# A change to a kernel

A Trainium2 kernel in Tile. Each change is traced through the code before it is run; then its result is given, and at the end why.

## The inputs

From the reference program:

~~~python
D_MODEL = 1024
BATCH = 1
SEQ = 256
DEPTH = 4
DEC_BATCH = 1
DEC_SEQ = 64
PAST_LEN = 512
CHUNK = 64
N_META = 16
N_MIXERS = 4
EXPAND = 2
E_WIDTH = EXPAND * D_MODEL
EPS = 1e-6
A_HEADS = 16
A_DK = E_WIDTH // A_HEADS
A_DV = E_WIDTH // A_HEADS
A_BLOCK = 16
B_WIDTH = E_WIDTH
B_BLOCKS = 8
B_BS = B_WIDTH // B_BLOCKS
B_CONV = 4
B_C = 8.0
C_HEADS = 16
C_NOPE = 128
C_ROPE = 64
C_V = E_WIDTH // C_HEADS
C_Q_LORA = 512
C_KV_LORA = 256
C_SCALE = (C_NOPE + C_ROPE) ** -0.5
ROPE_BASE = 10000.0
Q_BLOCK = 128
PAD_CHUNK = 2 ** 30
D_WIDTH = E_WIDTH
D_CONV = 31
NL_A = (DEPTH + 3) // 4
NL_B = (DEPTH + 2) // 4
NL_C = (DEPTH + 1) // 4
NL_D = DEPTH // 4
kernel_name = "hybrid_streaming_encoder_step"
F32 = jnp.float32
~~~

The reference program's inputs, by name, type and shape:

~~~text
x_prompt: float32 [1, 256, 1024]
x_sample: float32 [1, 64, 1024]
state_hgrn: float32 [1, 1, 16, 128, 128]
state_rglru_h: float32 [1, 1, 2048]
state_rglru_conv: float32 [1, 1, 3, 2048]
cache_mla_latent: float32 [1, 1, 528, 256]
cache_mla_rope: float32 [1, 1, 528, 64]
state_conformer_conv: float32 [1, 1, 30, 2048]
meta_tokens: float32 [16, 1024]
norm_pre: float32 [4, 1024]
norm_post: float32 [4, 1024]
a_w_in: float32 [1, 1024, 8192]
a_lb_logits: float32 [2, 2048]
a_norm_g: float32 [1, 128]
a_w_out: float32 [1, 2048, 1024]
b_w_in: float32 [1, 1024, 4096]
b_conv_w: float32 [1, 4, 2048]
b_conv_b: float32 [1, 2048]
b_wa: float32 [1, 8, 256, 256]
b_ba: float32 [1, 2048]
b_wx: float32 [1, 8, 256, 256]
b_bx: float32 [1, 2048]
b_lambda: float32 [1, 2048]
b_w_out: float32 [1, 2048, 1024]
c_w_in: float32 [1, 1024, 2880]
c_q_norm: float32 [1, 512]
c_kv_norm: float32 [1, 256]
c_w_uq: float32 [1, 512, 3072]
c_w_uk: float32 [1, 256, 2048]
c_w_uv: float32 [1, 256, 2048]
c_w_out: float32 [1, 2048, 1024]
d_w_in: float32 [1, 1024, 6144]
d_conv_w: float32 [1, 31, 2048]
d_conv_b: float32 [1, 2048]
d_ln_g: float32 [1, 2048]
d_ln_b: float32 [1, 2048]
d_w_out: float32 [1, 2048, 1024]
~~~

## The kernel

This version passes the check below. Parts that the changes do not touch are left out, as marked.

~~~python
import math
from contextlib import ExitStack
import numpy as np
import concourse.bacc as bacc
import concourse.bass as bass
import concourse.tile as tile
from concourse import mybir
F32 = mybir.dt.float32
F32R = mybir.dt.float32r
I32 = mybir.dt.int32
AF = mybir.ActivationFunctionType
OP = mybir.AluOpType
AX = mybir.AxisListType.X
PSUM = bass.MemoryType.PSUM
D = 1024
E = 2048
NS = 64
NP = 272
NT = NS + NP
NMETA = 16
NCACHE = 528
KD = D // 128
KE = E // 128
EPS = 1e-6
C_SCALE = 192.0 ** -0.5
DTAP = 31
PE_TAPS = 8
POOL_TAPS = 6
LN_SET = "natural_log_exp_and_others"
MPAR = {"a": 2, "b": 4, "c": 2, "d": 4}
VEC = {}
_n = 0
for _name, _w in (("npre", 32), ("npost", 32), ("lb0", 16), ("lb1", 16), ("ang", 1), ("bcw", 64), ("bcb", 16),
                  ("ba", 16), ("bx", 16), ("lam", 16), ("h0", 16), ("cqn", 4), ("ckn", 2), ("dcw", DTAP * 16),
                  ("dcb", 16), ("dlg", 16), ("dlb", 16), ("m0", 1), ("m1", 1)):
    VEC[_name] = (_n, _w)
    _n += _w
NVEC = _n
def out_groups(layer):
    mp = MPAR[layer]
    kg = 1024 // (128 * mp)
    return [(layer + "o1", i, 1024) for i in range(KE // kg)] + [(layer + "o2", m, 1024) for m in range(2 * mp, 16)]
def layer_groups(layer):
# ... lines 44 to 47 left out
    elif layer == "b":
        for n in range(8):
# ... lines 50 to 52 left out
            if n < 6:
                g += [("bg", 2 * n, 1024), ("bg", 2 * n + 1, 1024)]
        g += [("bg", j, 1024) for j in (12, 13, 14)] + [("bw", 7, 1024), ("bg", 15, 1024)]
    elif layer == "c":
        g += [("cq", i, 1024) for i in range(4)] + [("ck", i, 1024) for i in range(2)] + [("cp", 0, 1024)]
        ng = iter(range(16))
        cg = lambda n=1: [("cg", next(ng), 1024) for _ in range(n)]
        g += cg(4)
        g += [("cun", 0, 1024), ("cup", 0, 512), ("cuk", 0, 1024), ("cuv", 0, 1024)]
        for p in range(8):
            g += cg()
            g += [("cun", p + 1, 1024), ("cup", p + 1, 512)] if p < 7 else cg()
            if p % 2 and p < 7:
                g += [("cuk", (p + 1) // 2, 1024), ("cuv", (p + 1) // 2, 1024)]
            elif p in (0, 2, 4):
                g += cg()
    else:
        for j in range(16):
            g += [("db", j, 1024), ("da", j, 1024)]
            if 3 <= j < 13:
                g += [("dg", j - 3, 1024)]
        g += [("dg", j, 1024) for j in range(10, 16)]
    return g + out_groups(layer)
def all_groups(layers):
    return [x for l in layers for x in layer_groups(l)]
def _kxm(w, c0, n):
    k = w.shape[0] // 128
    return w[:, c0:c0 + n].reshape(k, 128, n).transpose(1, 0, 2)
# ... lines 81 to 108 left out
def _cols(a):
    a = np.asarray(a)
    n, c = a.shape
    return a.reshape(n, c // 128, 128).transpose(2, 0, 1).reshape(128, -1)
# ... lines 113 to 161 left out
OUTS = {"y": (128, KD, NT), "hg": (2, 128, 16, 128), "rh": (128, 2, 16), "rc": (128, 2, 16, 3), "lat": (128, 2, NT),
# ... lines 163 to 176 left out
class Weights:
    STAGE, SPLIT = 3, 5
    def __init__(self, tc, ctx, dram, groups):
        self.nc = tc.nc
        self.groups = groups
        self.off = np.cumsum([0] + [128 * n for _, _, n in groups])
        self.dram = dram
        self.stage = ctx.enter_context(tc.tile_pool(name="wstage", bufs=self.STAGE))
        self.split = ctx.enter_context(tc.tile_pool(name="wsplit", bufs=self.SPLIT))
        self.raw, self.parts = {}, {}
        self.nd = self.ns = self.cur = 0
    def dma(self, limit):
        while self.nd < min(limit, len(self.groups)):
            i = self.nd
            n = self.groups[i][2]
            t = self.stage.tile([128, 1024], F32, name="wraw")
            self.nc.sync.dma_start(t[:, :n], self.dram[int(self.off[i]):int(self.off[i + 1])].rearrange("(p n) -> p n", p=128))
            self.raw[i] = t
            self.nd += 1
    def tick(self):
        self.step()
        if self.ns - self.cur < 2:
            self.step()
    def step(self, lead=SPLIT - 2):
        i = self.ns
        if i < len(self.groups) and i <= self.cur + lead:
            self.dma(i + 1)
            n = self.groups[i][2]
            hi = self.split.tile([128, 1024], F32R, name="whi")
            lo = self.split.tile([128, 1024], F32R, name="wlo")
# ... lines 207 to 213 left out
    def second(self, i):
        if i in self.raw:
            hi, lo = self.parts[i]
            n = self.groups[i][2]
            self.nc.vector.tensor_tensor(lo[:, :n], self.raw.pop(i)[:, :n], hi[:, :n].bitcast(F32), op=OP.subtract)
    def get(self, name, idx):
        i = self.cur
        assert self.groups[i][:2] == (name, idx), (self.groups[i], name, idx)
        while self.ns <= i:
            self.step()
        self.second(i)
        self.cur += 1
        return self.parts.pop(i)
class Trunk:
    def __init__(self, tc, ctx, d, layers):
        self.tc, self.ctx, self.d, self.layers = tc, ctx, d, layers
        nc = self.nc = tc.nc
        self.V, self.A, self.G, self.PE = nc.vector, nc.scalar, nc.gpsimd, nc.tensor
        c = self.const = ctx.enter_context(tc.tile_pool(name="const", bufs=1))
        self.x = c.tile([128, KD, NT], F32, name="x")
        self.vec = c.tile([128, NVEC], F32, name="vec")
        self.ident = c.tile([128, 128], F32, name="ident")
        self.ones = c.tile([128, 128], F32, name="ones")
        self.eps = c.tile([128, 1], F32, name="eps")
        self.uh = c.tile([128, KD, NT], F32R, name="uh")
        self.ul = c.tile([128, KD, NT], F32R, name="ul")
        self.nrm = ctx.enter_context(tc.tile_pool(name="nrm", bufs=2))
        self.w = Weights(tc, ctx, d["wts"], all_groups(layers))
    def start(self):
        nc = self.nc
        for k in range(KD):
            nc.sync.dma_start(self.x[:, k], self.d["x0"][:, k])
        self.w.dma(Weights.STAGE)
        nc.scalar.dma_start(self.vec[:, :64], self.d["vec"][:, :64])
        nc.scalar.dma_start(self.vec[:, 64:], self.d["vec"][:, 64:])
        nc.scalar.dma_start(self.ident, self.d["k_ident"])
        self.V.memset(self.ones, 1.0)
        self.V.memset(self.eps, EPS)
    def col(self, name, i=0, n=1):
        o, _ = VEC[name]
        return self.vec[:, o + i:o + i + n]
    def pool(self, st, name, bufs, space=None):
        kw = {} if space is None else {"space": space}
        return st.enter_context(self.tc.tile_pool(name=name, bufs=bufs, reuse_waits="tile", **kw))
    def mm(self, out, l, r, start=True, stop=True):
        self.PE.matmul(out, l, r, start=start, stop=stop)
    def mm3(self, out, wh, wl, xh, xl, start, stop):
        self.mm(out, wh, xh, start, False)
        self.mm(out, wh, xl, False, False)
        self.mm(out, wl, xh, False, stop)
    def in_tile(self, name, idx):
        if self.early:
            self.w.tick()
            return self.early.pop((name, idx))
        if self.head is not None:
            self.open_psum()
        wh, wl = self.w.get(name, idx)
        out = self.acc()
        h = wh.rearrange("p (k c) -> p k c", k=KD)
        l = wl.rearrange("p (k c) -> p k c", k=KD)
        for k in range(KD):
            self.mm3(out[:, :NT], h[:, k], l[:, k], self.uh[:, k], self.ul[:, k], k == 0, k == KD - 1)
        self.w.tick()
        return out[:, :NT]
    def split(self, hi, lo, src):
        self.A.activation(hi, src, AF.Copy)
        self.V.tensor_tensor(lo, src, hi.bitcast(F32), op=OP.subtract)
    def rstd(self, ss, n, pool=None, name="rstd"):
        l = self.nrm.tile([128, NT], F32, name="lnss", bufs=1)
        r = (pool or self.nrm).tile([128, NT], F32, name=name)
        self.A.activation(l, ss, AF.Ln, scale=1.0 / n, bias=self.eps)
        self.A.activation(r, l, AF.Exp, scale=-0.5)
        return r
    def og_alloc(self, pool):
        self.oh = pool.tile([128, KE, NT], F32R, name="oh")
        self.ol = pool.tile([128, KE, NT], F32R, name="ol")
    def first_norm(self):
# ... lines 291 to 293 left out
        ss = hp.tile([128, 512], F32, name="hss")
        nc.scalar.preload_act_table_set(LN_SET)
        for k in range(KD):
            sq = self.nrm.tile([128, NT], F32, name="sq")
# ... lines 298 to 305 left out
    def first_tiles(self, i, r, upd):
        names = [g[:2] for g in layer_groups("abcd"[i])[:4]]
        hp = self.pool(self.head, "head4", 1, PSUM)
        accs = [hp.tile([128, 512], F32, name=f"hacc{j}") for j in range(4)]
# ... lines 310 to 312 left out
        for k in range(KD):
            u = self.nrm.tile([128, NT], F32, name="u32")
# ... lines 315 to 324 left out
        self.early = {n: a[:, :NT] for n, a in zip(names, accs)}
    def open_psum(self):
        assert not self.early
        self.head.close()
        self.head = None
        self.psum = ExitStack()
        self.psum_pools(self.psum)
    def outproj(self, i, layer, ready, close):
        nc, mp = self.nc, MPAR[layer]
        V, A, G = self.V, self.A, self.G
# ... lines 335 to 350 left out
        with ExitStack() as st:
            bp = self.pool(st, "bnd", 1)
            yg = bp.tile([128, KD, NT], F32, name="yg")
            sums = {n: bp.tile([128, NT], F32, name="sum" + n) for n in ("s" if last else "spqx")}
            tail = {}
            def add(n, m, t):
                if m == 7:
                    tail[n] = t
                elif m:
                    V.tensor_tensor(sums[n], sums[n], t, op=OP.add)
            def new(n, m):
                return sums[n] if m == 0 else bp.tile([128, NT], F32, name="sq" + n)
# ... lines 363 to 376 left out
            def xsq(m):
                q = new("x", m)
                A.activation(q, self.x[:, m], AF.Square)
                add("x", m, q)
# ... lines 381 to 385 left out
            S = {n: ps.tile([128, 512], F32, name="S" + n)[:, :NT] for n in "sqpx"}
            if last:
                S = {"s": S["s"]}
            pa = self.pool(pst, "bnd_a", 4, PSUM)
            todo = list(range(8))
            for m in range(mp, 8):
                acc = pa.tile([128, 512], F32, name="bacc")
# ... lines 393 to 416 left out
            if not last:
                t = bp.tile([128, NT], F32, name="sst")
# ... lines 419 to 423 left out
            def upd(k):
                t = bp.tile([128, NT], F32, name="xt")
                V.tensor_tensor(t, yg[:, k], r, op=OP.mult)
                V.tensor_tensor(self.x[:, k], self.x[:, k], t, op=OP.add)
# ... lines 428 to 435 left out
    def layer_a(self, i):
        nc, tc, V, A, G = self.nc, self.tc, self.V, self.A, self.G
        with ExitStack() as st0:
# ... lines 439 to 444 left out
            def psum_pools(ps):
                pacc = self.pool(ps, "a_acc", 2, PSUM)
                pp["p"] = self.pool(ps, "a_p", 2, PSUM)
                self.acc = lambda: pacc.tile([128, 512], F32, name="acc")
            self.psum_pools = psum_pools
            bank = lambda n: pp["p"].tile([128, 512], F32, name=n)
            scan = cp.tile([128, 704], F32, name="scan")
            tri = cp.tile([128, 128], I32, name="tri")
            nc.scalar.dma_start(scan, self.d["k_scan"])
            nc.scalar.dma_start(tri, self.d["k_tri"])
            c0, c1, n1 = (cp.tile([128, 16], F32, name=n) for n in ("c0", "c1", "n1"))
            mx, e0, e1 = (cp.tile([128, 16], F32, name=n) for n in ("lmx", "e0", "e1"))
# ... lines 457 to 467 left out
            th = cp.tile([128, 704], F32, name="th")
            sq = cp.tile([128, 704], F32, name="sqq")
            vv = cp.tile([128, 800], F32, name="vv")
            kc = cp.tile([128, 800], F32, name="kc")
            ats = [cp.tile([128, NT], F32, name=f"ats{j}") for j in range(2)]
# ... lines 473 to 480 left out
            U = {}
            def bl(t):
                return t[:, :704].rearrange("p (h b c) -> p h b c", h=2, c=32)
            def pr(z, o):
                return z[:, :, o:10:2]
            def scaled(out, z, f):
                V.tensor_tensor(out, z, f.unsqueeze(3).to_broadcast(list(z.shape)), op=OP.mult)
            def g_log(u):
                nc.scalar.preload_act_table_set(LN_SET)
                lf = w1.tile([128, 704], F32, name="lf")
# ... lines 491 to 494 left out
                kk = w1.tile([128, 704], F32, name="kk")
# ... lines 496 to 500 left out
            def g_scan(u):
                s = U[u]
                lf = s["lf"]
                cum = w1.tile([128, 704], F32, name="cum")
# ... lines 505 to 508 left out
                ek = w1.tile([128, 704], F32, name="ek")
                M = wk.tile([128, 2, 11], F32, name="M")
# ... lines 511 to 514 left out
            def g_small(u):
                s = U[u]
                M = s["M"]
                R, Dd, q2, k2, qf, kf = (wk.tile([128, 2, 11], F32, name=n) for n in ("R", "Dd", "q2", "k2", "qf", "kf"))
                pd = wk.tile([128, 2, 5], F32, name="pd")
                dc = wk.tile([128, 2], F32, name="dc")
# ... lines 521 to 537 left out
            def g_q(u):
                s = U[u]
                qt, kt = s["eq"], s["kk"]
                V.tensor_tensor(qt, sq, s["eq"], op=OP.mult)
                V.tensor_tensor(kt, kt, s["ek"], op=OP.mult)
                qc = wk.tile([128, 704], F32, name="qc")
                scaled(bl(kc), bl(kt), s["kf"])
                s.update(qt=qt, kt=kt, qc=qc)
            def g_k(u):
                s = U[u]
                qt, kt = s["qt"], s["kt"]
                q3, k3 = (w1.tile([128, 2, 5, 32], F32, name=n) for n in ("q3", "k3"))
                scaled(k3, bl(kt)[:, :, 0:10:2], pr(s["R"], 0))
                scaled(q3, bl(qt)[:, :, 1:10:2], pr(s["M"], 1))
                q6, k6 = (w1.tile([128, 2, 2, 64], F32, name=n) for n in ("q6", "k6"))
# ... lines 553 to 558 left out
            CH = ((0, 64), (64, 128), (192, 128), (320, 16))
            def tr(u, t, z, name):
                tp = bank("x")
                for n, (c, _) in enumerate(CH):
                    self.PE.transpose(tp[:, 128 * n:128 * n + 128], z[:, 352 * t + c:352 * t + c + 128], self.ident)
                o = w1.tile([128, 4, 128], F32, name=f"{name}{t}")
                A.activation(o.rearrange("p a b -> p (a b)"), tp, AF.Copy)
                U[u][name, t] = o
# ... lines 567 to 587 left out
            def upd(u, t):
# ... lines 589 to 593 left out
                sc = w1.tile([128, 2, 128], F32, name=f"sc{t}")
# ... lines 595 to 602 left out
            def out(u, t):
                s = U[u]
                h = 2 * u + t
                o = bank("o")
                st_ = {0: s["s0"][:, t], 2: s["sc", t][:, 0], 3: s["sc", t][:, 1]}
                for n, (c, w) in enumerate(CH):
                    self.mm(o[:, c:c + w], s["v", t][:w, n], ats[t][:w, c:c + w], True, n == 1)
                    if n != 1:
                        self.mm(o[:, c:c + w], st_[n], s["qc"][:, 352 * t + c:352 * t + c + w], False, True)
                q = wk.tile([128, NT], F32, name="osq")
                A.activation(q, o[:, :NT], AF.Square)
                s["o", t], s["osq", t] = o, q
            def fin(u, t):
                s = U[u]
                h = 2 * u + t
                ss = bank("y")
                self.mm(ss[:, :NT], self.ones, s["osq", t])
                r = self.rstd(ss[:, :NT], 128)
                n = w1.tile([128, NT], F32, name="on")
                V.scalar_tensor_tensor(n, s["o", t][:, :NT], self.col("ang"), r, op0=OP.mult, op1=OP.mult)
                V.tensor_tensor(n, n, s["sg"][:, t], op=OP.mult)
                self.split(self.oh[:, h], self.ol[:, h], n)
            def attend(u):
                return [lambda: (tr(u, 0, vv, "v"), tr(u, 1, vv, "v")),
                        lambda: (att(u, 0), tr(u, 0, kc, "k")),
                        lambda: (att(u, 1), tr(u, 1, kc, "k")),
                        lambda: (upd(u, 0), upd(u, 1)),
                        lambda: (out(u, 0), out(u, 1)),
                        lambda: (fin(u, 0), fin(u, 1))]
            gates = {("f", 1): g_log, ("i", 0): g_scan, ("i", 1): g_small, ("g", 0): g_q, ("g", 1): g_k}
            todo = []
            for u in range(8):
                sg = wk.tile([128, 2, NT], F32, name="sg")
                s0 = wk.tile([128, 2, 128], F32, name="s0")
                nc.sync.dma_start(s0, self.d["hs"][:, 2 * u:2 * u + 2])
                U[u] = {"sg": sg, "s0": s0, "sf": wk.tile([128, 2, 2, 128], F32, name="sf")}
# ... lines 639 to 656 left out
            def ready(k):
                if todo and (k % 2 == 0 or k >= 14):
                    todo.pop(0)()
                while todo and k >= 14:
                    todo.pop(0)()
            self.outproj(i, "a", ready, st.close)
    def layer_b(self, i):
        nc, tc, V, A, G = self.nc, self.tc, self.V, self.A, self.G
        T = 340
        with ExitStack() as st0:
# ... lines 667 to 672 left out
            def psum_pools(ps):
                pacc = self.pool(ps, "b_acc", 4, PSUM)
                pp["g"] = self.pool(ps, "b_gate", 4, PSUM)
                self.acc = lambda: pacc.tile([128, 512], F32, name="acc")
            self.psum_pools = psum_pools
            bh = cp.tile([128, 16, 3], F32, name="bh")
            nc.scalar.dma_start(bh, self.d["bh"])
            rc = cp.tile([128, 2, 16, 3], F32, name="rc")
            rh = cp.tile([128, 2, 16], F32, name="rh")
            ext = [cp.tile([128, 2, T + 4], F32, name=f"ext{j}") for j in range(2)]
# ... lines 683 to 685 left out
            sp4, sn4, ha, hx, t0 = (cp.tile([128, 16], F32, name=n) for n in ("sp4", "sn4", "ha", "hx", "spt"))
# ... lines 687 to 697 left out
            U = {}
            def conv(n, t):
                e = ext[n % 2]
                if t == 0:
                    U[n]["xc"] = wk.tile([128, 2, T], F32, name="xc")
                xc = U[n]["xc"]
                c = 2 * n + t
                V.tensor_scalar(xc[:, t], e[:, t, 0:T], self.col("bcw", c), self.col("bcb", c), op0=OP.mult, op1=OP.add)
                for j in range(1, 4):
                    V.scalar_tensor_tensor(xc[:, t], e[:, t, j:j + T], self.col("bcw", 16 * j + c), xc[:, t],
                                           op0=OP.mult, op1=OP.add)
                G.tensor_copy(rc[:, 0, c], e[:, t, 64:67])
                G.tensor_copy(rc[:, 1, c], e[:, t, 339:342])
            def conv_split(n):
                xh = wk.tile([128, 2, T], F32R, name="xh")
                xl = wk.tile([128, 2, T], F32R, name="xl")
                self.split(xh, xl, U[n]["xc"])
                U[n].update(xh=xh, xl=xl)
            def gate(n):
# ... lines 717 to 720 left out
                tr, ti = (w1.tile([128, 2, T], F32, name=z) for z in ("tr", "ti"))
                for o, b, g in ((tr, ha, 0), (ti, hx, 1)):
                    for t in range(2):
                        a = pp["g"].tile([128, 512], F32, name="gacc")[:, :T]
# ... lines 725 to 730 left out
            def decay(n):
                s = U[n]
                av, tz, w = (w1.tile([128, 2, T], F32, name=z) for z in ("av", "tz", "w"))
                for t in range(2):
                    c = slice(2 * n + t, 2 * n + t + 1)
                    A.activation(av[:, t], s["tr"][:, t], AF.Exp, scale=sn4[:, c], bias=sn4[:, c])
                    A.activation(tz[:, t], s["tr"][:, t], AF.Tanh, scale=sp4[:, c], bias=sp4[:, c])
                G.tensor_tensor(w, av, av, op=OP.mult)
                s.update(av=av, tz=tz, w=w)
            def mult(n):
                s = U[n]
                V.scalar_tensor_tensor(s["ti"], s["ti"], 1.0, s["xc"], op0=OP.add, op1=OP.mult)
                V.scalar_tensor_tensor(s["w"], s["w"], 1.0, s["tz"], op0=OP.add, op1=OP.mult)
            def root(n):
                s = U[n]
                A.activation(s["w"], s["w"], AF.Sqrt)
                G.memset(s["w"][:, :, 67:68], 1.0)
                G.memset(s["av"][:, :, 64:67], 0.0)
                V.scalar_tensor_tensor(s["ti"], s["ti"], 0.5, s["w"], op0=OP.mult, op1=OP.mult)
                G.memset(s["ti"][:, :, 64:67], 0.0)
            def recur(n):
                s = U[n]
                h = w1.tile([128, 2, T], F32, name="h")
                for t in range(2):
                    V.tensor_tensor_scan(h[:, t], s["av"][:, t], s["ti"][:, t], self.col("h0", 2 * n + t), op0=OP.mult, op1=OP.add)
                G.tensor_copy(rh[:, 0, 2 * n:2 * n + 2], h[:, :, 63])
                G.tensor_copy(rh[:, 1, 2 * n:2 * n + 2], h[:, :, 338])
                og = w1.tile([128, 2, NT], F32, name="og")
                V.scalar_tensor_tensor(og[:, :, :NS], h[:, :, :NS], 0.5, s["sg"][:, :, :NS], op0=OP.mult, op1=OP.mult)
                V.scalar_tensor_tensor(og[:, :, NS:], h[:, :, 67:339], 0.5, s["sg"][:, :, NS:], op0=OP.mult, op1=OP.mult)
                z = slice(2 * n, 2 * n + 2)
                self.split(self.oh[:, z], self.ol[:, z], og)
            def gtile(n, t):
                if t == 0:
                    U[n]["sg"] = wk.tile([128, 2, NT], F32, name="sgb", bufs=3)
                a = self.in_tile("bg", 2 * n + t)
                tg = w1.tile([128, NT], F32, name="tg")
                A.activation(tg, a, AF.Tanh, scale=0.5)
                V.scalar_tensor_tensor(U[n]["sg"][:, t], tg, 1.0, a, op0=OP.add, op1=OP.mult)
# ... lines 770 to 801 left out
            def ready(k):
                if steps and (k % 2 == 0 or k >= 12):
                    steps.pop(0)()
                while steps and k >= 14:
                    steps.pop(0)()
            nc.sync.dma_start(self.d["rc"], rc)
            def close():
                nc.sync.dma_start(self.d["rh"], rh)
                st.close()
            self.outproj(i, "b", ready, close)
    def layer_c(self, i):
        nc, tc, V, A, G = self.nc, self.tc, self.V, self.A, self.G
        NK = NCACHE + NS
        with ExitStack() as st:
            keep = self.pool(st, "c_keep", 1)
            sg = keep.tile([128, KE, NT], F32, name="sg")
# ... lines 818 to 821 left out
            def psum_pools(ps):
                pacc = self.pool(ps, "c_acc", 2, PSUM)
                pp["p"] = self.pool(ps, "c_p1", 1, PSUM)
                self.acc = lambda: pacc.tile([128, 512], F32, name="acc")
            self.psum_pools = psum_pools
            bank = lambda n: pp["p"].tile([128, 512], F32, name=n)
# ... lines 828 to 830 left out
            rp = cp.tile([128, 2, NT], F32, name="rp")
            pm = cp.tile([128, 2, 64], F32, name="pm")
            keyt = cp.tile([128, 2, NK], F32, name="keyt")
            keyk = cp.tile([128, 5, 256], F32, name="keyk")
            kps = cp.tile([128, NK], F32, name="kps")
# ... lines 836 to 844 left out
            def rope(out, ps):
                t = self.nrm.tile([128, NT], F32, name="u32")
                V.tensor_tensor(out, ps, rp[:, 0], op=OP.mult)
                V.tensor_tensor(t[0:64], ps[64:128], rp[0:64, 1], op=OP.mult)
                V.tensor_tensor(t[64:128], ps[0:64], rp[64:128, 1], op=OP.mult)
                V.tensor_tensor(out, out, t, op=OP.add)
            def gtile(n):
                a = self.in_tile("cg", n)
                t = self.nrm.tile([128, NT], F32, name="sq")
                A.activation(t, a, AF.Tanh, scale=0.5)
                V.scalar_tensor_tensor(sg[:, n], t, 1.0, a, op0=OP.add, op1=OP.mult)
            qr = wt.tile([128, 4, NT], F32, name="qr")
            kr = wt.tile([128, 2, NT], F32, name="kvr")
            qsq = wt.tile([128, NT], F32, name="qsq")
            ksq = wt.tile([128, NT], F32, name="ksq")
            for name, z, sq, n in (("cq", qr, qsq, 4), ("ck", kr, ksq, 2)):
                for j in range(n):
                    a = self.in_tile(name, j)
                    A.activation(z[:, j], a, AF.Copy)
                    q = sq if j == 0 else self.nrm.tile([128, NT], F32, name="sq")
# ... lines 865 to 867 left out
            kpe = cp.tile([128, NT], F32, name="kpe")
# ... lines 869 to 875 left out
            qh = cp.tile([128, 4, NT], F32R, name="qh")
            ql = cp.tile([128, 4, NT], F32R, name="ql")
            ckv = cp.tile([128, 2, NT], F32, name="ckv")
            kvh = cp.tile([128, 2, NP], F32R, name="kvh")
            kvl = cp.tile([128, 2, NP], F32R, name="kvl")
# ... lines 881 to 893 left out
            kp = cp.tile([128, 2, NP], F32, name="kp")
# ... lines 895 to 906 left out
            for t in range(2):
                z = tm.tile([128, 432], F32, name=f"Pp{t}")
                G.memset(z, 0.0)
                mx = tm.tile([128, 3], F32, name=f"mx{t}")
                sm = tm.tile([128, 3], F32, name=f"sm{t}")
# ... lines 912 to 915 left out
            def load_pair(p):
                uk = wk.tile([128, 2, 256], F32, name="ukt")
                uv = wk.tile([128, 2, 256], F32, name="uv")
                nc.sync.dma_start(uk, self.d["ukt"][:, 2 * p:2 * p + 2])
                o = int(self.w.off[self.w.groups.index(("cuv", p // 2, 1024))])
                src = self.d["wts"][o:o + 128 * 1024].rearrange("(p k c) -> p k c", p=128, k=2)
                nc.sync.dma_start(uv, src[:, :, 256 * (p % 2):256 * (p % 2) + 256])
                pairw[p] = (uk, uv)
            def queries(p, part):
                if part == 0:
                    load_pair(p)
                    hi, lo = self.w.get("cun", p)
                    qn = wk.tile([128, 2, NT], F32, name="qn")
                    Q[p] = {"qn": qn}
                    n = 2
                else:
                    hi, lo = self.w.get("cup", p)
                    n = 1
                h = hi[:, :512 * n].rearrange("p (k c) -> p k c", k=4)
                l = lo[:, :512 * n].rearrange("p (k c) -> p k c", k=4)
                for t in range(n):
                    a = self.acc()[:, :NT]
                    z = slice(128 * t, 128 * t + 128)
                    for k in range(4):
                        self.mm3(a, h[:, k, z], l[:, k, z], qh[:, k], ql[:, k], k == 0, k == 3)
                    self.w.tick()
                    if part == 0:
                        A.activation(qn[:, t], a, AF.Copy)
                    else:
                        qp = wk.tile([128, NT], F32, name="qp")
                        rope(qp, a)
                        qs = wk.tile([128, 2, 64], F32, name="qs")
                        V.tensor_tensor(qs, qp[:, :NS].unsqueeze(1).to_broadcast([128, 2, 64]), pm, op=OP.mult)
                        Q[p].update(qp=qp, qs=qs)
            def keys(qd):
# ... lines 951 to 953 left out
                kn = wk.tile([128, 4, NP], F32, name="kn")
# ... lines 955 to 962 left out
            def values(qd):
# ... lines 964 to 966 left out
                vt = wk.tile([128, 3, 512], F32, name="vt")
# ... lines 968 to 975 left out
            def s_qabs(p):
                uk, qn = pairw[p][0], Q[p]["qn"]
                a = misc()
                for l in range(2):
                    for t in range(2):
                        self.mm(a[:, 128 * l + 64 * t:128 * l + 64 * t + 64], uk[:, t, 128 * l:128 * l + 128], qn[:, t, :NS])
                q = tm.tile([128, 2, 128], F32, name="qabs")
                A.activation(q.rearrange("p a b -> p (a b)"), a[:, :256], AF.Copy)
                Q[p]["qa"] = q
            def s_score(p):
                s = pp["p"].tile([128, 2, 512], F32, name="ss")
                qa, qs = Q[p]["qa"], Q[p]["qs"].rearrange("p a b -> p (a b)")
                for b in range(2):
                    z = slice(296 * b, 296 * b + 296)
                    self.mm(s[:, b, :296], qa[:, 0], keyt[:, 0, z], True, False)
                    self.mm(s[:, b, :296], qa[:, 1], keyt[:, 1, z], False, False)
                    self.mm(s[:, b, :296], qs, kps[:, z], False, True)
                m2 = tm.tile([128, 2], F32, name="smx")
                mx = tm.tile([128, 1], F32, name="smx1")
                sm = tm.tile([128, 1], F32, name="ssm")
                P = tm.tile([128, NK], F32, name="Ps")
                V.tensor_reduce(m2, s[:, :, :296], axis=AX, op=OP.max)
                V.tensor_reduce(mx, m2, axis=AX, op=OP.max)
                V.tensor_scalar(mx, mx, -C_SCALE, None, op0=OP.mult)
                A.activation(P.rearrange("p (a b) -> p a b", a=2), s[:, :, :296], AF.Exp, scale=C_SCALE, bias=mx, accum_out=sm)
# ... lines 1001 to 1003 left out
            def s_tr(p):
                P = Q[p]["P"]
                a, b = bank("pt"), misc()
                for j in range(4):
                    self.PE.transpose(a[:, 128 * j:128 * j + 128], P[:, 128 * j:128 * j + 128], self.ident)
                self.PE.transpose(b[:80, :128], P[:, 512:], self.ident)
                pt = tm.tile([128, 5, 128], F32, name="spt")
                A.activation(pt[:, :4].rearrange("p a b -> p (a b)"), a, AF.Copy)
                V.tensor_copy(pt[:80, 4], b[:80, :128])
                Q[p]["pt"] = pt
            def s_olat(p):
                pt = Q[p]["pt"]
                a = misc()
                for l in range(2):
                    for j in range(5):
                        w = 128 if j < 4 else 80
                        self.mm(a[:, 128 * l:128 * l + 128], keyk[:w, j, 128 * l:128 * l + 128], pt[:w, j], j == 0, j == 4)
                o = tm.tile([128, 2, 128], F32, name="olat")
                A.activation(o.rearrange("p a b -> p (a b)"), a[:, :256], AF.Copy)
                Q[p]["ol"] = o
            def s_out(p):
                uv, o = pairw[p][1], Q[p]["ol"]
                a = misc()
                for t in range(2):
                    for l in range(2):
                        self.mm(a[:, 64 * t:64 * t + 64], uv[:, l, 128 * t:128 * t + 128], o[:, l, 64 * t:64 * t + 64], l == 0, l == 1)
                z = sg[:, 2 * p:2 * p + 2, :NS]
                V.scalar_tensor_tensor(z, a[:, :128].rearrange("p (a b) -> p a b", a=2), 0.5, z, op0=OP.mult, op1=OP.mult)
            QT = ((0, 16, 416, 16), (16, 128, 0, 144), (144, 128, 144, 272))
            def p_score(p, t):
                s = bank("sp")
                kn = quadw[p // 2][0][:, 2 * (p % 2) + t]
                qn, qp = Q[p]["qn"][:, t, NS:], Q[p]["qp"][:, NS:]
                for q0, nq, c, nk in QT:
                    self.mm(s[:nq, c:c + nk], qn[:, q0:q0 + nq], kn[:, :nk], True, False)
                    self.mm(s[:nq, c:c + nk], qp[:, q0:q0 + nq], kp[:, t, :nk], False, True)
                P, mx, sm = Pp[t]
                parts = ((0, 64, 0, 80, 0), (64, 128, 0, 144, 0), (0, 64, 144, 208, 1), (64, 128, 144, 272, 1), (0, 16, 416, 16, 2))
                for r0, r1, c, n, j in parts:
                    V.tensor_reduce(mx[r0:r1, j:j + 1], s[r0:r1, c:c + n], axis=AX, op=OP.max)
                V.tensor_scalar(mx, mx, -C_SCALE, None, op0=OP.mult)
                for r0, r1, c, n, j in parts:
                    A.activation(P[r0:r1, c:c + n], s[r0:r1, c:c + n], AF.Exp, scale=C_SCALE, bias=mx[r0:r1, j:j + 1],
                                 accum_out=sm[r0:r1, j:j + 1])
                rs = tm.tile([128, 3], F32, name="rs")
                V.reciprocal(rs, sm)
                V.tensor_scalar(P[:, :144], P[:, :144], rs[:, 0:1], None, op0=OP.mult)
                V.tensor_scalar(P[:, 144:416], P[:, 144:416], rs[:, 1:2], None, op0=OP.mult)
                V.tensor_scalar(P[:16, 416:], P[:16, 416:], rs[:16, 2:3], None, op0=OP.mult)
            def p_tr(p, t):
                P = Pp[t][0]
                a, b = bank("pt"), misc()
                tr = self.PE.transpose
                tr(a[:, 0:128], P[:, 16:144], self.ident)
                tr(a[:, 128:256], P[:, 160:288], self.ident)
                tr(a[:, 256:384], P[:, 288:416], self.ident)
                tr(b[:16, 0:16], P[:16, 416:432], self.ident[:16, :16])
                tr(b[:16, 16:144], P[:, 0:16], self.ident)
                tr(b[:16, 144:272], P[:, 144:160], self.ident)
                pt = tm.tile([128, 384], F32, name="ppt")
                pm_ = tm.tile([16, NP], F32, name="ppm")
                A.activation(pt, a[:, :384], AF.Copy)
                V.tensor_copy(pm_, b[:16, :NP])
                H[p, t] = (pt, pm_)
            def p_out(p, t):
                pt, pm_ = H.pop((p, t))
                vt = quadw[p // 2][1]
                z = slice(128 * (2 * (p % 2) + t), 128 * (2 * (p % 2) + t) + 128)
                o = bank("o")
                self.mm(o[:, :NP], vt[:16, 0, z], pm_, True, False)
                self.mm(o[:, 16:NP], vt[:, 1, z], pt[:, :256], False, False)
                self.mm(o[:, 144:NP], vt[:, 2, z], pt[:, 256:], False, True)
                h = 2 * p + t
                V.scalar_tensor_tensor(sg[:, h, NS:], o[:, :NP], 0.5, sg[:, h, NS:], op0=OP.mult, op1=OP.mult)
# ... lines 1078 to 1082 left out
            for p in range(8):
# ... lines 1084 to 1090 left out
                if p < 7:
                    queries(p + 1, 0)
                else:
                    gtile(next(ng))
                p_score(p, 0)
                s_tr(p)
                if p < 7:
# ... lines 1098 to 1101 left out
                if p in (0, 2, 4):
# ... lines 1103 to 1106 left out
                p_out(p, 0)
                if p % 2 and p < 7:
                    values((p + 1) // 2)
            p_tr(7, 1)
# ... lines 1111 to 1114 left out
            def ready(k):
                for j in ((0, 1, 2) if k == 0 else (k + 2,)):
                    if j < KE:
                        self.split(self.oh[:, j], self.ol[:, j], sg[:, j])
            self.outproj(i, "c", ready, lambda: None)
    def layer_d(self, i):
        nc, tc, V, A, G = self.nc, self.tc, self.V, self.A, self.G
        T = 366
        with ExitStack() as st:
            cp = self.pool(st, "d_keep", 1)
            stw = ExitStack()
            ep = self.pool(stw, "d_const", 1)
            wk = self.pool(stw, "d_work", 2)
            w3 = self.pool(stw, "d_work3", 3)
            w4 = self.pool(stw, "d_work4", 4)
            pp = {}
            def psum_pools(ps):
                pacc = self.pool(ps, "d_acc", 4, PSUM)
                pp["c"] = self.pool(ps, "d_cv", 4, PSUM)
                self.acc = lambda: pacc.tile([128, 512], F32, name="acc")
            self.psum_pools = psum_pools
            NPT, NGT = PE_TAPS, POOL_TAPS
            dh = ep.tile([128, 16, 30], F32, name="dh")
            nc.scalar.dma_start(dh, self.d["dh"])
            G.tensor_scalar(dh, dh, 2.0, None, op0=OP.mult)
            cc = ep.tile([128, 2, 16, 30], F32, name="cc")
            NX = 5
            ext = [ep.tile([128, 396], F32, name=f"dext{j}") for j in range(NX)]
            for e in ext:
                G.memset(e[:, 94:124], 0.0)
            dw = ep.tile([128, DTAP * 16], F32, name="dw")
            V.tensor_scalar(dw, self.col("dcw", 0, DTAP * 16), 0.5, None, op0=OP.mult)
            wh = ep.tile([128, NPT * 16], F32R, name="dwh")
            wl = ep.tile([128, NPT * 16], F32, name="dwl")
            A.activation(wh, dw[:, :NPT * 16], AF.Copy)
            V.tensor_tensor(wl, dw[:, :NPT * 16], wh.bitcast(F32), op=OP.subtract)
            onesE = cp.tile([128, 128], F32, name="onesE")
            V.memset(onesE, 1.0 / E)
            call = cp.tile([128, KE, NT], F32, name="call")
            sg = cp.tile([128, KE, NT], F32, name="dsg")
            s1 = cp.tile([128, NT], F32, name="s1")
            s2 = cp.tile([128, NT], F32, name="s2")
            cv, bg, ag, late = {}, [], [], []
            def tap(n, j):
                return dw[:, 16 * n + j:16 * n + j + 1]
            def diags(j):
                h = wk.tile([128, NPT, 128], F32R, name="dgh")
                l = wk.tile([128, NPT, 128], F32R, name="dgl")
                for n in range(NPT):
                    c = slice(16 * n + j, 16 * n + j + 1)
                    A.activation(h[:, n], self.ident, AF.Copy, scale=wh[:, c].bitcast(F32))
                    A.activation(l[:, n], self.ident, AF.Copy, scale=wl[:, c])
                    yield
                cv[j, "dg"] = h, l
            def pool_taps(j):
                for n in range(NPT, NPT + NGT):
                    conv_pool(j, n)
                    yield
                cv[j, "pd"] = True
            def conv_pe(j):
                while (j, "dg") not in cv:
                    pump_act(1)
                (h, l), (eh, el) = cv.pop((j, "dg")), cv.pop((j, "e"))
                c = cv[j] = pp["c"].tile([128, 512], F32, name="cv")
                for n in range(NPT):
                    z = slice(n, n + T)
                    self.mm3(c[:, :T], h[:, n], l[:, n], eh[:, z], el[:, z], n == 0, n == NPT - 1)
            def conv_pool(j, n):
                e = ext[j % NX]
                if n == NPT:
                    p = cv[j, "p"] = w4.tile([128, T], F32, name="gp")
                    A.activation(p, e[:, n:n + T], AF.Copy, scale=tap(n, j))
                else:
                    q = w3.tile([128, T], F32, name="gq")
                    A.activation(q, e[:, n:n + T], AF.Copy, scale=tap(n, j))
                    G.tensor_tensor(cv[j, "p"], cv[j, "p"], q, op=OP.add)
            def conv_dve(js):
                for n in range(NPT + NGT, DTAP):
                    for j in js:
                        c = cv[j]
                        V.scalar_tensor_tensor(c[:, :T], ext[j % NX][:, n:n + T], tap(n, j), c[:, :T], op0=OP.mult, op1=OP.add)
                        yield
                for j in js:
                    c = cv[j]
                    while (j, "pd") not in cv:
                        pump_act(1)
                    V.tensor_tensor(c[:, :T], c[:, :T], cv.pop((j, "p")), op=OP.add)
                    yield
                    late.append(lambda j=j, c=c: finish(j, c))
            def finish(j, c):
                b = self.col("dcb", j)
                A.activation(call[:, j, :NS], c[:, :NS], AF.Identity, bias=b)
                A.activation(call[:, j, NS:], c[:, 94:T], AF.Identity, bias=b)
                q = s2 if j == 0 else self.nrm.tile([128, NT], F32, name="sq")
# ... lines 1209 to 1211 left out
                elif j < 15:
                    G.tensor_tensor(s1, s1, call[:, j], op=OP.add)
                    G.tensor_tensor(s2, s2, q, op=OP.add)
                else:
                    cv["q15"] = q
            def pump_act(n):
                while n and ag:
                    try:
                        next(ag[0])
                        n -= 1
                    except StopIteration:
                        ag.pop(0)
            def pump(n, na=3):
                while late:
                    late.pop(0)()
                pump_act(na)
                while n and bg:
                    try:
                        next(bg[0])
                        n -= 1
                    except StopIteration:
                        bg.pop(0)
            def gtile(j):
                A.activation(sg[:, j], self.in_tile("dg", j), AF.Silu)
            for j in range(16):
                e = ext[j % NX]
                if j >= 4 and j % 2 == 0:
                    while len(bg) > 1:
                        pump(1)
                t = wk.tile([128, NT], F32, name="sig")
                b = self.in_tile("db", j)
                A.activation(t, b, AF.Tanh, scale=0.5)
                pump(5)
                a = self.in_tile("da", j)
                G.tensor_copy(e[:, 0:30], dh[:, j])
                pump(5)
                V.scalar_tensor_tensor(e[:, 124:396], t[:, NS:], 1.0, a[:, NS:], op0=OP.add, op1=OP.mult)
                V.scalar_tensor_tensor(e[:, 30:94], t[:, :NS], 1.0, a[:, :NS], op0=OP.add, op1=OP.mult)
                eh = wk.tile([128, 396], F32R, name="eh")
                el = wk.tile([128, 396], F32R, name="el")
                A.activation(eh, e, AF.Copy)
                cv[j, "e"] = eh, el
                ag.append(diags(j))
                ag.append(pool_taps(j))
                if j == 1:
                    self.open_psum()
                if j:
                    conv_pe(j - 1)
                    if j % 2 == 0:
                        bg.append(conv_dve((j - 2, j - 1)))
                pump(3)
                V.tensor_tensor(el, e, eh.bitcast(F32), op=OP.subtract)
                pump(2)
                G.tensor_scalar(cc[:, 0, j], e[:, 64:94], 0.5, None, op0=OP.mult)
                G.tensor_scalar(cc[:, 1, j], e[:, 366:396], 0.5, None, op0=OP.mult)
                if 3 <= j < 13:
                    gtile(j - 3)
                    pump(5)
            gtile(10)
            conv_pe(15)
            bg.append(conv_dve((14, 15)))
            pump(8)
            for j in (11, 12, 13):
                gtile(j)
                pump(9 if j < 13 else 1000)
            pump(0)
            nc.sync.dma_start(self.d["cc"], cc)
            mu, m2 = (pp["c"].tile([128, 512], F32, name="cv")[:, :NT] for _ in range(2))
            self.mm(mu, onesE, s1, True, False)
            self.mm(m2, onesE, s2, True, False)
            self.mm(mu, onesE, call[:, 15], False, True)
            self.mm(m2, onesE, cv["q15"], False, True)
            gtile(14)
            nc.scalar.preload_act_table_set(LN_SET)
            var = self.nrm.tile([128, NT], F32, name="sq")
            A.activation(var, mu, AF.Square)
            V.tensor_tensor(var, m2, var, op=OP.subtract)
            A.activation(var, var, AF.Ln, bias=self.eps)
            A.activation(m2, var, AF.Exp, scale=-0.5)
            stw.close()
            self.og_alloc(self.pool(st, "og", 1))
            tpool = self.pool(st, "d_t", 5)
            T1 = {}
            def norm(k):
                t = T1[k] = tpool.tile([128, NT], F32, name="dt")
                V.tensor_tensor(t, call[:, k], mu, op=OP.subtract)
                V.tensor_tensor(t, t, m2, op=OP.mult)
                A.activation(t, t, AF.Silu, scale=self.col("dlg", k), bias=self.col("dlb", k))
            def ready(k, ahead=0):
                for j in (range(4) if k < 0 else (k + 4,)):
                    if j < KE:
                        norm(j)
                for j in (range(3) if k < 0 else (k + 3,)):
                    if j < KE:
                        G.tensor_tensor(T1[j], T1[j], sg[:, j], op=OP.mult)
                for j in (range(2) if k < 0 else (k + 2,)):
                    if j < KE:
                        self.split(self.oh[:, j], self.ol[:, j], T1.pop(j))
            ready(-1)
            gtile(15)
            self.outproj(i, "d", ready, lambda: None)
def build(nc, arrays, layers="abcd"):
    d = {}
    for n, a in arrays.items():
        d[n] = nc.dram_tensor(f"in_{n}_dram", a.shape, mybir.dt.from_np(a.dtype), kind="ExternalInput").ap()
    for n, s in OUTS.items():
        d[n] = nc.dram_tensor(f"out_{n}_dram", s, F32, kind="ExternalOutput").ap()
    with tile.TileContext(nc) as tc, ExitStack() as ctx:
        t = Trunk(tc, ctx, d, layers)
        ctx.enter_context(tc.manual_schedule())
        t.start()
        t.first_tiles("abcd".index(layers[0]), t.first_norm(), lambda k: None)
        for l in layers:
            getattr(t, "layer_" + l)("abcd".index(l))
def kernel(**inputs):
    from concourse.bass_utils import run_bass_kernel_spmd
    nc = bacc.Bacc("TRN2", target_bir_lowering=False, num_devices=1)
    arrays = pack({k: np.asarray(v) for k, v in inputs.items()}, "abcd")
    build(nc, arrays)
    r = run_bass_kernel_spmd(nc, [{f"in_{k}_dram": v for k, v in arrays.items()}], core_ids=[0]).results[0]
    return unpack({k: r[f"out_{k}_dram"] for k in OUTS})
~~~

## The check

Each version is built for the chip and then run in the instruction-level simulator with its race detector on. The run must end, and the outputs must be finite and agree with the reference within bounds. A version can fail by a data race, a semaphore race, a deadlock, NaN or inf, wrong values, a read of memory that it has not written, or a refusal by the build. The simulator fills memory that was never written with NaN and refuses most reads of bytes that still belong to an earlier tile. Tile gives a tile its slot at its first write; tiles of one tag take their slots in the order in which the code first writes them, while other ready work may be reordered; a deadlock over slots is found when the kernel is built.

## Change 1, to the kernel above

~~~diff
--- before.py
+++ after.py
@@ -25,6 +25,7 @@
 C_SCALE = 192.0 ** -0.5
 DTAP = 31
 PE_TAPS = 8
+PE_TAPS_END = 16
 POOL_TAPS = 6
 LN_SET = "natural_log_exp_and_others"
 MPAR = {"a": 2, "b": 4, "c": 2, "d": 4}
@@ -1037,6 +1038,9 @@
                 for q0, nq, c, nk in QT:
                     self.mm(s[:nq, c:c + nk], qn[:, q0:q0 + nq], kn[:, :nk], True, False)
                     self.mm(s[:nq, c:c + nk], qp[:, q0:q0 + nq], kp[:, t, :nk], False, True)
+                H[p, t] = s
+            def p_soft(p, t):
+                s = H.pop((p, t))
                 P, mx, sm = Pp[t]
                 parts = ((0, 64, 0, 80, 0), (64, 128, 0, 144, 0), (0, 64, 144, 208, 1), (64, 128, 144, 272, 1), (0, 16, 416, 16, 2))
                 for r0, r1, c, n, j in parts:
@@ -1094,11 +1098,13 @@
                     gtile(next(ng))
                 p_score(p, 0)
                 s_tr(p)
+                p_soft(p, 0)
                 if p < 7:
                     queries(p + 1, 1)
                 s_olat(p)
                 p_score(p, 1)
                 p_tr(p, 0)
+                p_soft(p, 1)
                 if p in (0, 2, 4):
                     gtile(next(ng))
                 elif p in (1, 3, 5):
@@ -1126,7 +1132,7 @@
             ep = self.pool(stw, "d_const", 1)
             wk = self.pool(stw, "d_work", 2)
             w3 = self.pool(stw, "d_work3", 3)
-            w4 = self.pool(stw, "d_work4", 4)
+            w4 = self.pool(stw, "d_work4", 6)
             pp = {}
             def psum_pools(ps):
                 pacc = self.pool(ps, "d_acc", 4, PSUM)
@@ -1138,16 +1144,18 @@
             nc.scalar.dma_start(dh, self.d["dh"])
             G.tensor_scalar(dh, dh, 2.0, None, op0=OP.mult)
             cc = ep.tile([128, 2, 16, 30], F32, name="cc")
-            NX = 5
+            NX = 7
+            npe = lambda j: PE_TAPS_END if j >= 14 else NPT
+            NPM = max(NPT, PE_TAPS_END)
             ext = [ep.tile([128, 396], F32, name=f"dext{j}") for j in range(NX)]
             for e in ext:
                 G.memset(e[:, 94:124], 0.0)
             dw = ep.tile([128, DTAP * 16], F32, name="dw")
             V.tensor_scalar(dw, self.col("dcw", 0, DTAP * 16), 0.5, None, op0=OP.mult)
-            wh = ep.tile([128, NPT * 16], F32R, name="dwh")
-            wl = ep.tile([128, NPT * 16], F32, name="dwl")
-            A.activation(wh, dw[:, :NPT * 16], AF.Copy)
-            V.tensor_tensor(wl, dw[:, :NPT * 16], wh.bitcast(F32), op=OP.subtract)
+            wh = ep.tile([128, NPM * 16], F32R, name="dwh")
+            wl = ep.tile([128, NPM * 16], F32, name="dwl")
+            A.activation(wh, dw[:, :NPM * 16], AF.Copy)
+            V.tensor_tensor(wl, dw[:, :NPM * 16], wh.bitcast(F32), op=OP.subtract)
             onesE = cp.tile([128, 128], F32, name="onesE")
             V.memset(onesE, 1.0 / E)
             call = cp.tile([128, KE, NT], F32, name="call")
@@ -1157,31 +1165,33 @@
             cv, bg, ag, late = {}, [], [], []
             def tap(n, j):
                 return dw[:, 16 * n + j:16 * n + j + 1]
-            def diags(j):
+            def diags(j, n0):
                 h = wk.tile([128, NPT, 128], F32R, name="dgh")
                 l = wk.tile([128, NPT, 128], F32R, name="dgl")
                 for n in range(NPT):
-                    c = slice(16 * n + j, 16 * n + j + 1)
+                    c = slice(16 * (n0 + n) + j, 16 * (n0 + n) + j + 1)
                     A.activation(h[:, n], self.ident, AF.Copy, scale=wh[:, c].bitcast(F32))
                     A.activation(l[:, n], self.ident, AF.Copy, scale=wl[:, c])
                     yield
-                cv[j, "dg"] = h, l
+                cv[j, "dg", n0] = h, l
             def pool_taps(j):
-                for n in range(NPT, NPT + NGT):
+                for n in range(npe(j), npe(j) + NGT):
                     conv_pool(j, n)
                     yield
                 cv[j, "pd"] = True
             def conv_pe(j):
-                while (j, "dg") not in cv:
-                    pump_act(1)
-                (h, l), (eh, el) = cv.pop((j, "dg")), cv.pop((j, "e"))
+                eh, el = cv.pop((j, "e"))
                 c = cv[j] = pp["c"].tile([128, 512], F32, name="cv")
-                for n in range(NPT):
-                    z = slice(n, n + T)
-                    self.mm3(c[:, :T], h[:, n], l[:, n], eh[:, z], el[:, z], n == 0, n == NPT - 1)
+                for n0 in range(0, npe(j), NPT):
+                    while (j, "dg", n0) not in cv:
+                        pump_act(1)
+                    h, l = cv.pop((j, "dg", n0))
+                    for n in range(NPT):
+                        z = slice(n0 + n, n0 + n + T)
+                        self.mm3(c[:, :T], h[:, n], l[:, n], eh[:, z], el[:, z], n0 + n == 0, n0 + n == npe(j) - 1)
             def conv_pool(j, n):
                 e = ext[j % NX]
-                if n == NPT:
+                if n == npe(j):
                     p = cv[j, "p"] = w4.tile([128, T], F32, name="gp")
                     A.activation(p, e[:, n:n + T], AF.Copy, scale=tap(n, j))
                 else:
@@ -1189,7 +1199,7 @@
                     A.activation(q, e[:, n:n + T], AF.Copy, scale=tap(n, j))
                     G.tensor_tensor(cv[j, "p"], cv[j, "p"], q, op=OP.add)
             def conv_dve(js):
-                for n in range(NPT + NGT, DTAP):
+                for n in range(npe(js[0]) + NGT, DTAP):
                     for j in js:
                         c = cv[j]
                         V.scalar_tensor_tensor(c[:, :T], ext[j % NX][:, n:n + T], tap(n, j), c[:, :T], op0=OP.mult, op1=OP.add)
@@ -1235,7 +1245,7 @@
                 A.activation(sg[:, j], self.in_tile("dg", j), AF.Silu)
             for j in range(16):
                 e = ext[j % NX]
-                if j >= 4 and j % 2 == 0:
+                if j % 2 == 0:
                     while len(bg) > 1:
                         pump(1)
                 t = wk.tile([128, NT], F32, name="sig")
@@ -1247,18 +1257,17 @@
                 pump(5)
                 V.scalar_tensor_tensor(e[:, 124:396], t[:, NS:], 1.0, a[:, NS:], op0=OP.add, op1=OP.mult)
                 V.scalar_tensor_tensor(e[:, 30:94], t[:, :NS], 1.0, a[:, :NS], op0=OP.add, op1=OP.mult)
-                eh = wk.tile([128, 396], F32R, name="eh")
-                el = wk.tile([128, 396], F32R, name="el")
+                eh = w3.tile([128, 396], F32R, name="eh")
+                el = w3.tile([128, 396], F32R, name="el")
                 A.activation(eh, e, AF.Copy)
                 cv[j, "e"] = eh, el
-                ag.append(diags(j))
+                for n0 in range(0, npe(j), NPT):
+                    ag.append(diags(j, n0))
                 ag.append(pool_taps(j))
-                if j == 1:
-                    self.open_psum()
-                if j:
-                    conv_pe(j - 1)
-                    if j % 2 == 0:
-                        bg.append(conv_dve((j - 2, j - 1)))
+                if j >= 2:
+                    conv_pe(j - 2)
+                    if j % 2:
+                        bg.append(conv_dve((j - 3, j - 2)))
                 pump(3)
                 V.tensor_tensor(el, e, eh.bitcast(F32), op=OP.subtract)
                 pump(2)
@@ -1267,7 +1276,10 @@
                 if 3 <= j < 13:
                     gtile(j - 3)
                     pump(5)
+            conv_pe(14)
+            pump(8)
             gtile(10)
+            pump(5)
             conv_pe(15)
             bg.append(conv_dve((14, 15)))
             pump(8)
~~~

### Trace

1. The diff, hunk by hunk.
 - `PE_TAPS_END = 16` is new.
 - Layer c: `p_score` stores its PSUM tile in `H[p, t]`, and the softmax moves to `p_soft`. `p_soft(p, 0)` follows `s_tr(p)`, and `p_soft(p, 1)` follows `p_tr(p, 0)`.
 - `d_work4` goes from 4 to 6 buffers (tag "gp").
 - `NX` goes from 5 to 7, and `npe(j)` and `NPM` are new. `wh` and `wl` widen from 128 to 256 columns.
 - `diags` takes `n0`. `pool_taps`, `conv_pe`, `conv_pool` and `conv_dve` use `npe`.
 - The drain guard loses `j >= 4`.
 - `eh` and `el` move to the 3-buffer pool. The explicit `open_psum` goes. `conv_pe` lags by 2, and pairs join `bg` at odd j.
 - The tail becomes `conv_pe(14)`, `pump(8)`, `gtile(10)`, `pump(5)`, `conv_pe(15)`.

2. Could `H` keys clash? For (p,0), `p_score` sets the score tile, `p_soft` pops it, `p_tr` stores (pt, pm_) and `p_out` pops that. For (p,1), the key is set and popped in the same trip before `p_tr(p, 1)`. The "sp" bank is written by `p_score(p, 1)` only after `p_soft(p, 0)` in the code. `p_tr(p, 0)` reads `Pp[0]`, while the later `p_soft(p, 1)` writes `Pp[1]`. The trip's first calls are left out, but the softmax only moves later, so no reader of the old `Pp[1]` loses its place.

3. Is `pp["c"]` open without the explicit call? If `early` holds the first four layer d groups (db0, da0, db1, da1), it is empty after j=1. At j=2 `in_tile("db", 2)` finds `early` false and `head` set, and opens PSUM. The first `conv_pe(0)` comes later in that trip. Closed by `if self.head is not None`.

4. Are the taps right for j=14 and 15? PE takes 0..15 in chunks n0=0 and 8, the pool taps are 16..21 and the vector taps 22..30, which makes 31. The largest `wh` column is 16*15+15=255, below 256. `start` holds only for n0+n=0, and `stop` at 15. The widest read is 30+366=396, which is the width of `ext`.

5. Ring of `ext`: at even j, at most the pair (j-4, j-3) may remain in `bg`, so everything up to j-5 is traced. Trip j overwrites j-7 and trip j+1 overwrites j-6. Both are done, pool taps included, because `conv_dve` waits for `"pd"`. `eh` of trip j reuses that of j-3, read by `conv_pe(j-3)` in trip j-1. "gp" with 6 slots is likewise behind.

6. SBUF in layer d, bytes per partition from the printed tiles:
 - constants 36,456; weights 53,248; `nrm` 9,408; `d_keep` 46,208
 - `d_const` 1920+3840+11088+1984+2048=20,880
 - `d_work` 16384+2688=19,072; `d_work3` 4392+9504=13,896; `d_work4` 8,784
 The sum is 207,952. The Trainium skill's SBUF page gives about 208 KiB usable, which is 212,992. It fits, with about 5,000 bytes over for anything in left-out lines.

7. Tags "dgh" and "dgl", 2 slots. Up to 13, `diags(j)` starts only after `conv_pe(j-2)`. The second chunk of 14 takes the slot of 13. After its append in trip 14 the scalar steps are 3+3, then 3+3 before `conv_pe(13)` in trip 15, so 12 less a leftover of at most 2. The first chunk uses 8, so the second starts before `conv_pe(13)` is written. Is that a cycle? `conv_pe(13)` needs `eh`, `el` and diags of 13, and the "cv" slot of 9, all from earlier instructions. The matmuls of da15 use weights stepped earlier. ScalarE stalls there, but PE reaches `conv_pe(13)`, so no cycle shows.

8. Tag "cv" in `d_cv`, 4 slots. `conv_pe(14)` writes the 15th tile, which needs the slot of `cv[10]`. The last reader of `cv[10]` is `finish(10)`, an ACTIVATE traced from `late`. Is it traced by then? The pair (10, 11) has (31-14)*2=34 tap yields plus 2 add yields. `late.append` for 10 runs only on the 36th `next`.
 - Earlier pairs: (0,1) joins at j=3 and gets 10 steps there, 20 at j=4 and 10 at j=5 before the next append, which is 40, against 37 needed to exhaust it. Each later pair, up to (8,9), gets the same 40. So `len(bg) > 1` never holds at an even trip, and (10,11) starts alone.
 - (10,11) joins at j=13. `3 <= j < 13` is false, so only `pump(3)` and `pump(2)` follow: 5.
 - j=14: 5+5+3+2=15, total 20.
 - j=15: 5+5=10, total 30. (12,13) joins, then 3+2: total 35.
 The loop ends with 35 calls made. The 35th added the pool part of 10 and yielded. `finish(10)` is not yet even in `late`.

9. What follows in the code? `conv_pe(14)` comes at once; it can call only `pump_act`, which does not drain `late`. Slots 10, 11, 12 and 13 are all held. Then `pump(8)` empties `late` first (nothing in it) and makes calls 36 and 37, which append `finish(10)` and `finish(11)`. `late` is not emptied again within that call. `gtile(10)` then issues 24 matmuls and the Silu ACTIVATE reading them. Only `pump(5)` after it emits `finish(10)`.

10. The waits: the first matmul of `conv_pe(14)` waits for the release of `cv[10]`, hence for `finish(10)` on ScalarE. `finish(10)` stands behind the Silu of `gtile(10)`. The Silu needs the matmuls of `gtile(10)`, which stand behind `conv_pe(14)` on PE. The Trainium skill's PSUM page states that ScalarE's queue is strict FIFO and that matmuls start and complete in program order. `build` enters `tc.manual_schedule()`, so the written order per engine is taken to hold. The circle closes.

11. Does the removed order explain the need? Before, (10,11) joined at j=12 and the drain at j=14 ended it before `conv_pe(14)` in trip 15. Now (10,11) would need a drain at "j=16", which does not exist, and the new tail has none before `conv_pe(14)`.

12. Weighing: layer c, taps, rings and SBUF close on the printed lines. The one fault is the "cv" slot at `conv_pe(14)`, one generator step short of queuing `finish(10)` and a whole `pump` short of emitting it. It depends on no timing, only on the traced order. The forecast is a slot deadlock, found while the kernel is built. The remaining doubt is whether the builder's manual schedule could move `gtile(10)` or `finish(10)` ahead.

Verdict before the run: it deadlocks (chance of passing: 14 in 100).

### Result

The version deadlocked.

~~~text
DeadlockException: Deadlock detected!
Tile cv_13073 (needed by I-13074, InstMatmult from kernel.py::260) is waiting for a slot of tag 'cv' (without tag= or offset=, a tile's tag is its name) of pool 'd_cv' (bufs=4); all of that tag's slots are held by cv_12550, cv_12731, cv_12885, cv_13028.
Tile wraw_13376 (needed by I-13377, InstDMACopy from kernel.py::194) is waiting for a slot of tag 'wraw' (without tag= or offset=, a tile's tag is its name) of pool 'wstage' (bufs=3); all of that tag's slots are held by wraw_13007, wraw_13170, wraw_13329.
If the tiles on a line above must be live at the same time, raise bufs= for their tag or give some of them another tag.
  line 1342, in kernel: build(nc, arrays)
  line 1331, in build: with tile.TileContext(nc) as tc, ExitStack() as ctx:
~~~

## Trying a fix

Steps 8 to 10 found this fault. `cv_13073` is the fifteenth tile, for `conv_pe(14)`; the four named holders are tiles 10 to 13, and `finish(10)` is untraced. The stopped matmuls likely hold the `wraw` tiles. A repair can end pair (10,11) and emit `finish(10)` before `conv_pe(14)`.

~~~diff
--- before.py
+++ after.py
@@ -1277,4 +1277,6 @@
                     gtile(j - 3)
                     pump(5)
+            while len(bg) > 1:
+                pump(1, 0)
             conv_pe(14)
             pump(8)
~~~

Call 36 queues `finish(10)`; the next pump emits it before call 37 ends the pair. Tile 14 then gets its slot, and `pump(8)` emits `finish(11)` before `conv_pe(15)`. The argument 0 adds no diagonal builds ahead of `conv_pe(14)`. Tiles 12 and 13 are released before `mu` and `m2`. The remaining risk is a second fault, in left-out lines or from a race, that the build error hid; it seems small. Chance of passing: 84 in 100.

The patched version passed the check.

The words "`finish(10)` is untraced" hold only up to the point where `conv_pe(14)` is written; the code writes it later, in the `pump(5)` behind `gtile(10)`, and the build stopped on leaving the `TileContext`, after that.

The run confirms the forecast: with pair (10,11) drained first the kernel builds and passes, though it was not run on a chip. The patch cures the fault and gives up no hunk of the change. By the code, `pump(8)` moved ahead of `conv_pe(14)` with a `pump(0, 0)` after it would serve too. That stopped matmuls hold the `wraw` tiles is a guess at left-out lines.

## Why change 1 failed

The deciding rule is Tile's: a new tile of a tag whose slots are all taken waits for the last use of an earlier tile. Where the written order per engine holds, as here, that use must not stand, on its own engine, behind work that waits, directly or through another engine's queue, for the new tile's first write.

Before the change, the pair joined in trip 12 and had 35 calls after the two `pump(5)` of trip 14. `pump(3)` there made calls 36 and 37, and `pump(2)` wrote `finish(10)`, one trip ahead of `conv_pe(14)`.

On a chip. The build stops while the instructions are being ordered, so no program exists and nothing reaches a chip.

The trace in hindsight. The trace's forecast was right, and steps 8 to 10 decided it.

Step 11 is false where it says "the drain at j=14 ended it". At the start of trip 14 `bg` held one pair, so the guard did not fire. The pair ended inside `pump(3)` of that trip.

The result settles step 12's doubt: the builder did not move `gtile(10)` or `finish(10)` out of the circle. The build's report names no space shortage, and the patched version's pass supports the closings on SBUF, the rings and layer c. Step 2 leaned on left-out calls at the start of each trip, and step 3 on partly left-out `layer_groups`.

To carry over. When a change shifts the trip in which work joins a generator queue, count the generator calls up to each new tile of a bounded tag. Where the written order per engine holds, as under `tc.manual_schedule()`, check that the last reader of the slot being reused does not stand, on its own engine, behind the new tile's first write or behind an instruction that depends on that write or on work queued after it. A last reader that is merely written later is no fault by itself: by step 7 the second diagonal chunk of 14 is written before `conv_pe(13)`, the last reader of its slot, and the patched version passed.
